# Decode cache feeding: latent pages split between the SP queue and GpSimd gathers, rotary rows all gathered, and an 18-slot page ring

A Trainium2 kernel in raw Bass, reviewed for correctness before it was run.

## The reference

~~~python
import jax, jax.numpy as jnp
from jax import lax
import numpy as np
D_MODEL = 1024
BATCH = 1
SEQ = 1024
DEPTH = 1
DEC_BATCH = 8
DEC_SEQ = 8
PAST_LEN = 4096
PAGE_SIZE = 128
MLA_HEADS = 8
NOPE_DIM = 64
ROPE_DIM = 32
V_DIM = 64
Q_LORA = 384
KV_LORA = 256
MLA_WIDTH = MLA_HEADS * V_DIM
MLA_SCALE = (NOPE_DIM + ROPE_DIM) ** -0.5
ROPE_THETA = 10000.0
Q_BLOCK = 128
CONV_DIM = D_MODEL // 2
CONV_WIDTH = 3
MEM_LEN = 256
X_HEADS = 4
X_HEAD_DIM = 128
X_WIDTH = X_HEADS * X_HEAD_DIM
X_SCALE = X_HEAD_DIM ** -0.5
N_BRANCH = 3
NORM_EPS = 1e-6
DEEPNORM_ALPHA = (2 * DEPTH) ** 0.25
DEEPNORM_BETA = (8 * DEPTH) ** -0.25
NEG_INF = -1e30
SPLIT_SIZES = (Q_LORA, KV_LORA, ROPE_DIM, MLA_WIDTH,
               CONV_DIM, CONV_DIM, CONV_DIM, CONV_DIM,
               X_WIDTH, X_WIDTH, N_BRANCH * D_MODEL)
IN_COLS = int(sum(SPLIT_SIZES))
SPLIT_POINTS = tuple(int(v) for v in np.cumsum(SPLIT_SIZES)[:-1])
kernel_name = "hybrid_mla_shortconv_memxattn_step"
def _rms_norm(x, g):
    xf = x.astype(jnp.float32)
    y = xf * lax.rsqrt(jnp.mean(xf * xf, axis=-1, keepdims=True) + NORM_EPS)
    return (y * g.astype(jnp.float32)).astype(x.dtype)
def _layer_norm(x, g, b):
    xf = x.astype(jnp.float32)
    mu = jnp.mean(xf, axis=-1, keepdims=True)
    var = jnp.mean(jnp.square(xf - mu), axis=-1, keepdims=True)
    y = (xf - mu) * lax.rsqrt(var + NORM_EPS)
    return (y * g.astype(jnp.float32) + b.astype(jnp.float32)).astype(x.dtype)
def _rope(x, pos):
    half = ROPE_DIM // 2
    inv_freq = ROPE_THETA ** (-jnp.arange(half, dtype=jnp.float32) * (2.0 / ROPE_DIM))
    ang = pos.astype(jnp.float32)[:, None] * inv_freq[None, :]
    shape = (ang.shape[0],) + (1,) * (x.ndim - 3) + (half,)
    cos = jnp.cos(ang).reshape(shape)
    sin = jnp.sin(ang).reshape(shape)
    xf = x.astype(jnp.float32)
    x1, x2 = xf[..., :half], xf[..., half:]
    return jnp.concatenate([x1 * cos - x2 * sin, x1 * sin + x2 * cos], axis=-1).astype(x.dtype)
def _project(h, pos, w_in, q_norm_g, kv_norm_g, w_uq, w_uk):
    b, s, _ = h.shape
    (c_q, c_kv, k_r, z_mla, conv_b, conv_c, conv_h, z_conv,
     q_x, z_x, gates) = jnp.split(h @ w_in, SPLIT_POINTS, axis=-1)
    q = (_rms_norm(c_q, q_norm_g) @ w_uq).reshape(b, s, MLA_HEADS, NOPE_DIM + ROPE_DIM)
    q_lat = jnp.einsum("bshn,chn->bshc", q[..., :NOPE_DIM], w_uk)
    q_rope = _rope(q[..., NOPE_DIM:], pos)
    c_kv = _rms_norm(c_kv, kv_norm_g)
    k_r = _rope(k_r, pos)
    pre = conv_c * conv_h
    q_x = q_x.reshape(b, s, X_HEADS, X_HEAD_DIM)
    return q_lat, q_rope, c_kv, k_r, z_mla, conv_b, pre, z_conv, q_x, z_x, gates
def _latent_attention(q_lat, q_rope, ckv, kr, q_pos, k_pos):
    scores = (jnp.einsum("bqhc,btc->bhqt", q_lat, ckv)
              + jnp.einsum("bqhr,btr->bhqt", q_rope, kr)).astype(jnp.float32) * MLA_SCALE
    mask = k_pos[None, :] <= q_pos[:, None]
    scores = jnp.where(mask, scores, NEG_INF)
    p = jax.nn.softmax(scores, axis=-1).astype(ckv.dtype)
    return jnp.einsum("bhqt,btc->bqhc", p, ckv)
def _mla_prompt(q_lat, q_rope, c_kv, k_r, w_uv):
    b, s = q_lat.shape[:2]
    nb = s // Q_BLOCK
    pos = jnp.arange(s, dtype=jnp.int32)
    def to_blocks(t):
        return jnp.moveaxis(t.reshape((b, nb, Q_BLOCK) + t.shape[2:]), 1, 0)
    def one_block(args):
        ql, qr, qp = args
        return _latent_attention(ql, qr, c_kv, k_r, qp, pos)
    o = lax.map(one_block, (to_blocks(q_lat), to_blocks(q_rope), pos.reshape(nb, Q_BLOCK)))
    o = jnp.moveaxis(o, 0, 1).reshape(b, s, MLA_HEADS, KV_LORA)
    return jnp.einsum("bshc,chv->bshv", o, w_uv).reshape(b, s, MLA_WIDTH)
def _mla_sample(q_lat, q_rope, c_kv_new, k_r_new, cache_ckv, cache_kr, layer, page_table, w_uv):
    b, s = q_lat.shape[:2]
    past = page_table.shape[1] * PAGE_SIZE
    k_pos = jnp.arange(past + s, dtype=jnp.int32)
    q_pos = past + jnp.arange(s, dtype=jnp.int32)
    def one_seq(args):
        pt, ql, qr, cn, kn = args
        ckv = jnp.concatenate([cache_ckv[layer, pt].reshape(past, KV_LORA), cn], axis=0)
        kr = jnp.concatenate([cache_kr[layer, pt].reshape(past, ROPE_DIM), kn], axis=0)
        return _latent_attention(ql[None], qr[None], ckv[None], kr[None], q_pos, k_pos)[0]
    o = lax.map(one_seq, (page_table, q_lat, q_rope, c_kv_new, k_r_new))
    return jnp.einsum("bshc,chv->bshv", o, w_uv).reshape(b, s, MLA_WIDTH)
def _short_conv(pre, prev, conv_w):
    s = pre.shape[1]
    full = jnp.concatenate([prev, pre], axis=1)
    out = sum(conv_w[k] * full[:, k:k + s] for k in range(CONV_WIDTH))
    return out, full[:, -(CONV_WIDTH - 1):]
def _mem_kv(mem, w_mk, w_mv):
    b, m, _ = mem.shape
    return ((mem @ w_mk).reshape(b, m, X_HEADS, X_HEAD_DIM),
            (mem @ w_mv).reshape(b, m, X_HEADS, X_HEAD_DIM))
def _cross_attention(q_x, mem_k, mem_v):
    b, s = q_x.shape[:2]
    scores = jnp.einsum("bshd,bmhd->bhsm", q_x, mem_k).astype(jnp.float32) * X_SCALE
    p = jax.nn.softmax(scores, axis=-1).astype(mem_v.dtype)
    return jnp.einsum("bhsm,bmhd->bshd", p, mem_v).reshape(b, s, X_WIDTH)
def _merge(h, y_mla, z_mla, y_conv, z_conv, y_x, z_x, gates,
           w_p_mla, w_p_conv, w_p_x, w_o, ln_g, ln_b):
    b, s, d = h.shape
    g = jax.nn.sigmoid(gates.astype(jnp.float32)).astype(h.dtype).reshape(b, s, N_BRANCH, d)
    m = (g[:, :, 0] * ((y_mla * jax.nn.silu(z_mla)) @ w_p_mla)
         + g[:, :, 1] * ((y_conv * jax.nn.silu(z_conv)) @ w_p_conv)
         + g[:, :, 2] * ((y_x * jax.nn.silu(z_x)) @ w_p_x))
    return _layer_norm(DEEPNORM_ALPHA * h + m @ w_o, ln_g, ln_b)
def setup_inputs(seed: int = 0) -> dict:
    key = jax.random.key(seed)
    ks = iter(jax.random.split(key, 32))
    def nrm(shape, scale=1.0):
        return jax.random.normal(next(ks), shape, jnp.float32) * scale
    n_pages = PAST_LEN // PAGE_SIZE
    n_used = DEC_BATCH * n_pages
    n_pool = n_used + n_used // 4
    page_table = jax.random.permutation(next(ks), n_pool)[:n_used].reshape(DEC_BATCH, n_pages).astype(jnp.int32)
    L = DEPTH
    return {
        "x_prompt": nrm((BATCH, SEQ, D_MODEL)),
        "x_sample": nrm((DEC_BATCH, DEC_SEQ, D_MODEL)),
        "mem_prompt": nrm((BATCH, MEM_LEN, D_MODEL)),
        "cache_ckv": nrm((L, n_pool, PAGE_SIZE, KV_LORA)),
        "cache_kr": nrm((L, n_pool, PAGE_SIZE, ROPE_DIM)),
        "cache_conv": nrm((L, DEC_BATCH, CONV_WIDTH - 1, CONV_DIM)),
        "cache_mem_k": nrm((L, DEC_BATCH, MEM_LEN, X_HEADS, X_HEAD_DIM)),
        "cache_mem_v": nrm((L, DEC_BATCH, MEM_LEN, X_HEADS, X_HEAD_DIM)),
        "page_table": page_table,
        "w_in": nrm((L, D_MODEL, IN_COLS), D_MODEL ** -0.5),
        "q_norm_g": 1.0 + nrm((L, Q_LORA), 0.01),
        "kv_norm_g": 1.0 + nrm((L, KV_LORA), 0.01),
        "w_uq": nrm((L, Q_LORA, MLA_HEADS * (NOPE_DIM + ROPE_DIM)), Q_LORA ** -0.5),
        "w_uk": nrm((L, KV_LORA, MLA_HEADS, NOPE_DIM), KV_LORA ** -0.5),
        "w_uv": nrm((L, KV_LORA, MLA_HEADS, V_DIM), KV_LORA ** -0.5),
        "conv_w": nrm((L, CONV_WIDTH, CONV_DIM), CONV_WIDTH ** -0.5),
        "w_mk": nrm((L, D_MODEL, X_WIDTH), D_MODEL ** -0.5),
        "w_mv": nrm((L, D_MODEL, X_WIDTH), D_MODEL ** -0.5),
        "w_p_mla": nrm((L, MLA_WIDTH, D_MODEL), MLA_WIDTH ** -0.5),
        "w_p_conv": nrm((L, CONV_DIM, D_MODEL), CONV_DIM ** -0.5),
        "w_p_x": nrm((L, X_WIDTH, D_MODEL), X_WIDTH ** -0.5),
        "w_o": nrm((L, D_MODEL, D_MODEL), DEEPNORM_BETA * D_MODEL ** -0.5),
        "ln_g": 1.0 + nrm((L, D_MODEL), 0.01),
        "ln_b": nrm((L, D_MODEL), 0.01),
    }
def reference(x_prompt, x_sample, mem_prompt, cache_ckv, cache_kr, cache_conv, cache_mem_k,
              cache_mem_v, page_table, w_in, q_norm_g, kv_norm_g, w_uq, w_uk, w_uv, conv_w,
              w_mk, w_mv, w_p_mla, w_p_conv, w_p_x, w_o, ln_g, ln_b):
    pos_p = jnp.arange(x_prompt.shape[1], dtype=jnp.float32)
    pos_s = PAST_LEN + jnp.arange(x_sample.shape[1], dtype=jnp.float32)
    hp, hs = x_prompt, x_sample
    ckv_p, kr_p, conv_p, memk_p, memv_p, ckv_s, kr_s, conv_s = [], [], [], [], [], [], [], []
    for l in range(DEPTH):
        (q_lat, q_rope, c_kv, k_r, z_mla, conv_b, pre, z_conv,
         q_x, z_x, gates) = _project(hp, pos_p, w_in[l], q_norm_g[l], kv_norm_g[l], w_uq[l], w_uk[l])
        y_mla = _mla_prompt(q_lat, q_rope, c_kv, k_r, w_uv[l])
        zero_prev = jnp.zeros((hp.shape[0], CONV_WIDTH - 1, CONV_DIM), pre.dtype)
        conv_out, conv_state = _short_conv(pre, zero_prev, conv_w[l])
        mem_k, mem_v = _mem_kv(mem_prompt, w_mk[l], w_mv[l])
        y_x = _cross_attention(q_x, mem_k, mem_v)
        hp = _merge(hp, y_mla, z_mla, conv_b * conv_out, z_conv, y_x, z_x, gates,
                    w_p_mla[l], w_p_conv[l], w_p_x[l], w_o[l], ln_g[l], ln_b[l])
        ckv_p.append(c_kv); kr_p.append(k_r); conv_p.append(conv_state)
        memk_p.append(mem_k); memv_p.append(mem_v)
        (q_lat, q_rope, c_kv, k_r, z_mla, conv_b, pre, z_conv,
         q_x, z_x, gates) = _project(hs, pos_s, w_in[l], q_norm_g[l], kv_norm_g[l], w_uq[l], w_uk[l])
        y_mla = _mla_sample(q_lat, q_rope, c_kv, k_r, cache_ckv, cache_kr, l, page_table, w_uv[l])
        conv_out, conv_state = _short_conv(pre, cache_conv[l], conv_w[l])
        y_x = _cross_attention(q_x, cache_mem_k[l], cache_mem_v[l])
        hs = _merge(hs, y_mla, z_mla, conv_b * conv_out, z_conv, y_x, z_x, gates,
                    w_p_mla[l], w_p_conv[l], w_p_x[l], w_o[l], ln_g[l], ln_b[l])
        ckv_s.append(c_kv); kr_s.append(k_r); conv_s.append(conv_state)
    return (hp, hs,
            jnp.stack(ckv_p), jnp.stack(kr_p), jnp.stack(conv_p),
            jnp.stack(memk_p), jnp.stack(memv_p),
            jnp.stack(ckv_s), jnp.stack(kr_s), jnp.stack(conv_s))
_drawn_inputs = setup_inputs
def setup_inputs(seed=0):
    import zlib
    import numpy as np
    out = dict(_drawn_inputs(seed))
    spreads = {}
    factors = {'cache_ckv': 8.0,
     'cache_kr': 8.0,
     'cache_mem_k': 4.407,
     'cache_mem_v': 3.513,
     'q_norm_g': 8.0,
     'kv_norm_g': 5.642,
     'w_uq': 3.374,
     'w_uk': 3.754,
     'w_p_x': 3.294,
     'ln_g': 5.643,
     'ln_b': 5.817}
    for name, (base, spread) in spreads.items():
        noise = np.random.default_rng([zlib.crc32(name.encode()), seed]).standard_normal(out[name].shape)
        drawn = base * np.exp(spread * noise) if base else spread * noise
        out[name] = __import__('jax').numpy.asarray(drawn.astype(out[name].dtype))
    for name, factor in factors.items():
        out[name] = (out[name] * factor).astype(out[name].dtype)
    return out
~~~

## The kernel before

This version passed the check below.

Parts that the change does not touch are left out, as marked.

~~~python
from contextlib import ExitStack
import numpy as np
import concourse.bass as bass
from concourse import mybir
F32 = mybir.dt.float32
F32R = mybir.dt.float32r
I32 = mybir.dt.int32
ALU = mybir.AluOpType
ACT = mybir.ActivationFunctionType
AX = mybir.AxisListType.X
P = 128
BANK = 512
TOP = 229344
D = 1024
KT = D // P
SEQ, DECB, DECS, MEM = 1024, 8, 8, 256
CONV_W = 3
NS = DECB * DECS
T = SEQ + NS
NPT = SEQ // P
NT = NPT + 1
PAST, PAGE = 4096, 128
NPAGES = PAST // PAGE
H, NOPE, ROPE, VD = 8, 64, 32, 64
QK = NOPE + ROPE
HALF = ROPE // 2
QL, KVL = 384, 256
QT, CT = QL // P, KVL // P
MLAW, CONVD, XH, XD = H * VD, D // 2, 4, 128
XW = XH * XD
LAT = QL + KVL + ROPE
MLA_SCALE = float(QK) ** -0.5
X_SCALE = float(XD) ** -0.5
EPS = 1e-6
ALPHA = 2.0 ** 0.25
NEG = -1e30
C_ZM = LAT
C_B = C_ZM + MLAW
C_C = C_B + CONVD
C_H = C_C + CONVD
C_ZC = C_H + CONVD
C_QX = C_ZC + CONVD
C_ZX = C_QX + XW
C_G = C_ZX + XW
KV_EARLY, KV_MID, DEC_SPACE = 2, 3, 61088
PIECES = [(0, 384), (384, 352), (736, 352)]
NP = len(PIECES)
# ... lines 48 to 51 left out
class Map:
    def __init__(self, nc, at):
        self.nc, self.at = nc, at
    def __call__(self, name, shape, dt=F32):
        n = 4
        for s in shape[1:]:
            n *= s
        t = self.nc.alloc_sbuf_tensor_at(name, shape, dt, offset=self.at)
        self.at += (n + 31) // 32 * 32
        return t
def project_latents(nc, ps, a, k, at):
    m = Map(nc, k["low"])
    xs, junk = m("p1_xs", [P, 2, D]), m("p1_junk", [P, QL])
    W = LAT + XW
    m = Map(nc, k["high"])
    RAW, CUT = 7, 256
    wr = m("p1_wr", [P, RAW, LAT])
    NW = 2 * KT
# ... lines 70 to 330 left out
HEAD_PARTS = (2, 0, 3, 1)
def make_qkv(nc, ps, a, k, at):
# ... lines 333 to 345 left out
    LAST = NPT
# ... lines 347 to 536 left out
BLOCKS = [3, 0, 2, 1]
def prompt_attention(nc, ps, a, k, at):
# ... lines 539 to 543 left out
    PR, PT, LAG = 8, 4, 3
    QB = 2 * P
# ... lines 546 to 552 left out
    NB = len(blocks)
    units = [(h, 2 * j + e) for h, j in blocks for e in range(2)]
    NU = len(units)
# ... lines 556 to 559 left out
    PAIRS = [[((0, 0), (0, 1)), ((0, 2), (0, 3))], [((1, 0), (2, 0))], [((2, 1), (2, 2))], [((3, 0), (3, 1))]]
# ... lines 561 to 566 left out
    ring = []
    for g in range(NB + LAG):
        ring += chunks(g - LAG)[:2] + turns(g) + chunks(g - LAG)[2:]
    place = {r: p for p, r in enumerate(ring)}
    chunk_no = {r: c for c, r in enumerate([r for r in ring if r[0] == "chunk"])}
# ... lines 572 to 578 left out
    with ExitStack() as c:
# ... lines 580 to 606 left out
        def _(pe):
# ... lines 608 to 659 left out
            behind = []
            for g in range(NB + LAG):
                if g < NB:
                    scores(2 * g)
                if not pairs(g - LAG):
                    scores(2 * g + 1)
                    for item in turns(g):
                        turn(item)
                for x, pair in enumerate(pairs(g - LAG)):
                    for item in pair:
                        turn_probs(item)
# ... lines 671 to 681 left out
        def _(act):
# ... lines 683 to 704 left out
            def keep_low(g):
# ... lines 706 to 709 left out
                nc.scalar.activation(low[:, g % 2, q0:QB], ps[VD:2 * VD, 6 + g % 2, q0:QB], ACT.Copy).then_inc(low_done, 1)
            for g in range(NB + LAG + 1):
                mine = [item for item in chunks(g - LAG) if chunk_no[item] % 2 == 0]
                if 1 <= g <= NB:
                    exp(2 * g - 1)
# ... lines 715 to 720 left out
                for item in mine[1:]:
                    keep(item)
                if g > LAG:
                    keep_low(g - LAG - 1)
        @block.vector
        def _(dve):
# ... lines 727 to 744 left out
            def recip(n):
                dve.wait_ge(exped, n + 1)
                if n >= PR:
                    dve.wait_ge(normed, n - PR + 1)
                dve.reciprocal(rec[:, n % PR:n % PR + 1], tot[:, n % PR:n % PR + 1]).then_inc(recd, 1)
            def join(g):
                h, j = blocks[g]
                q0 = 0 if j else P
                out = k["y_mla"][(h % 2) * VD:(h % 2 + 1) * VD, h // 2, j * QB:(j + 1) * QB]
                dve.wait_ge(low_done, g + 1)
                if q0:
                    dve.tensor_copy(out[:, 0:q0], ps[0:VD, 6 + g % 2, 0:q0])
                dve.tensor_tensor(out[:, q0:QB], ps[0:VD, 6 + g % 2, q0:QB], low[:, g % 2, q0:QB],
                                  ALU.add).then_inc(y_done, 1)
            for g in range(NB + LAG + 1):
                mine = [item for item in chunks(g - LAG) if chunk_no[item] % 2 == 1]
                if 1 <= g <= NB:
                    recip(2 * g - 2)
                if g < NB:
                    row_max(2 * g)
                for item in mine[:1]:
                    keep(item)
                if 1 <= g <= NB:
                    recip(2 * g - 1)
                if g < NB:
                    row_max(2 * g + 1)
                for item in turns(g):
                    lower(item)
                for item in mine[1:]:
                    keep(item)
                if g > LAG:
                    join(g - LAG - 1)
        @block.gpsimd
        def _(pool):
            for n in range(NU):
                w = (units[n][1] + 1) * P
                pool.wait_ge(recd, n + 1)
                nc.gpsimd.tensor_scalar(pr[:, n % PR, 0:w], pr[:, n % PR, 0:w], rec[:, n % PR:n % PR + 1], None,
                                        ALU.mult).then_inc(normed, 1)
G = NPAGES // 4
NG = DECB * G
S, LAG, AHEAD, NAT, NSC, RAWR, IN_FLIGHT = 4, G, 6, G + 11, G + 4, 8, 4
def decode_space(nc, k, at):
    e = {}
    m = Map(nc, at)
    e["qlat"], e["qrope"] = m("p5_qlat", [P, CT, DECB, H * DECS]), m("p5_qrope", [P, DECB, H * DECS])
    e["mask"] = m("p5_mask", [H * DECS, DECB, NS])
    e["pages"], e["rows"] = m("p5_pages", [P, DECB * NPAGES], I32), m("p5_rows", [P, NG], I32)
    e["row_in"] = m("p5_row_in", [P, 1])
    e["raw_r"] = m("p5_rawr", [P, RAWR, 4 * ROPE])
    e["end"] = k["top"] + 4 * QT * H * QK - 16 * NAT * KVL
    assert m.at <= e["end"]
    m = Map(nc, e["end"])
    e["raw_c"] = m("p5_rawc", [P, NAT, 4, KVL])
    e["raw_in"] = [k["sem"](f"p5_raw_in{j}") for j in range(NAT)]
    e["raw_r_in"] = [k["sem"](f"p5_raw_r_in{j}") for j in range(RAWR)]
    e["q_rows"] = Map(nc, k["q_rows_at"])("p5_q_rows", [P, 2, KVL // 32, H * DECS])
    e["q_in"] = [k["sem"](f"p5_q_in{j}") for j in range(2)]
    e["keys_done"] = k["sem"]("p5_keys_done")
    m = Map(nc, k["keys_at"])
    e["kT"], e["rT"] = m("p5_kT", [P, 2 * S, 4, KVL // 32, 32]), m("p5_rT", [P, 2 * S, 4, 32])
    return e
def key_slot(n):
    return (n + S) % (2 * S)
def turn_key_group(dve, e, n):
    s = n % NAT
    dve.wait_ge(e["raw_in"][s], 16 * (n // NAT + 1))
    return dve.transpose(e["kT"][:, key_slot(n)].rearrange("p a d w -> p (a d w)"),
                         e["raw_c"][:, s].rearrange("p a c -> p (a c)"))
def turn_rotary(dve, e, n):
    for x in (n, n + 1):
        dve.wait_ge(e["raw_r_in"][x % RAWR], (64 if x % 2 else 16) * (x // RAWR + 1))
    s, x = n % RAWR, key_slot(n)
    return dve.transpose(e["rT"][:, x:x + 2].rearrange("p x a w -> p (x a w)"),
                         e["raw_r"][:, s:s + 2, :].rearrange("p x w -> p (x w)"))
def load_queries(sp, k, e, b):
    for i in range(4):
        sp.dma_start(e["q_rows"][32 * i:32 * (i + 1), b % 2, :, :], k["q_kept"][b]).then_inc(e["q_in"][b % 2], 16)
def gather_pages(nc, a, e, n):
    x = n - IN_FLIGHT
    if x >= 0:
        nc.gpsimd.wait_ge(e["raw_in"][x % NAT], 16 * (x // NAT + 1))
    rows_in = a["cache_ckv"].rearrange("o n (p a) c -> (o n p) (a c)", a=4)
    nc.gpsimd.indirect_dma_start(e["raw_c"][:, n % NAT, :, :].rearrange("p a c -> p (a c)"), None, rows_in,
                                 bass.IndirectOffsetOnAxis(e["rows"][:, n:n + 1], 0),
                                 bounds_check=32 * a["cache_ckv"].shape[1] - 1).then_inc(e["raw_in"][n % NAT], 16)
def load_rotary(sp, a, e, regs, n):
    s = n % RAWR
    sp.load(regs, e["pages"][0:1, 4 * n:4 * n + 4])
    for j in range(4):
        page = sp.snap(regs[j], min_val=0, max_val=a["cache_kr"].shape[1] - 1)
        sp.dma_start(e["raw_r"][32 * j:32 * (j + 1), s, :],
                     a["cache_kr"][0, bass.ds(page, 1)].rearrange("o (p a) c -> (o p) (a c)", a=4)
                     ).then_inc(e["raw_r_in"][s], 16)
def gather_rotary(nc, a, e, n):
    rows_in = a["cache_kr"].rearrange("o n (p a) c -> (o n p) (a c)", a=4)
    nc.gpsimd.indirect_dma_start(e["raw_r"][:, n % RAWR, :], None, rows_in,
                                 bass.IndirectOffsetOnAxis(e["rows"][:, n:n + 1], 0),
                                 bounds_check=32 * a["cache_ckv"].shape[1] - 1).then_inc(e["raw_r_in"][n % RAWR], 16)
def cross_prompt(nc, ps, a, k, at, e):
    m = Map(nc, at)
    MT = MEM // P
    mem, memTh = k["mem"], m("p4_memTh", [P, KT, MEM], F32R)
    wuk, qlat, qrope = k["ukv"][:, 0], e["qlat"], e["qrope"]
    w = k["w_mk"], m("p4_w", [P, KT, XW])
    mkv = m("p4_mkv", [P, 2, MT, XW])
    kT = m("p4_kT", [P, XH, MEM])
    PR = 4
    pr, pt = m("p4_pr", [P, PR, MEM]), m("p4_pt", [P, 2, MT, BANK])
    wukT, qsT = m("p5_wukT", [NOPE, H, KVL]), m("p5_qsT", [NOPE, H, NS])
    nmax, tot, rec = m("p4_nmax", [P, PR]), m("p4_tot", [P, PR]), m("p4_rec", [P, PR])
    assert m.at <= k["dec_at"]
    m = Map(nc, e["end"])
    memTl = m("p4_memTl", [P, KT, MEM], F32R)
    wh, wl = m("p4_wh", [P, 2, KT, XW], F32R), m("p4_wl", [P, 2, KT, XW], F32R)
    assert m.at <= TOP - 4 * 2 * CT * H * VD
    KV_BANK, LAT_BANK, KT_BANK = ((7, 4), (5, 6)), (1, 2), (0, 3)
    units = [(4 * b + i, h) for b in range(NPT // 4) for h in range(XH) for i in range(4)]
    NU = len(units)
    with ExitStack() as c:
        sem = lambda n: k["sem"]("p4_" + n)
        w_got, out = sem("w_got"), k["stored"][1]
        got, pages_in, rows_done = sem("got"), sem("pages_in"), sem("rows_done")
        q_turned, q_kept, uk_turned, uk_kept = sem("q_turned"), sem("q_kept"), sem("uk_turned"), sem("uk_kept")
        lat_done, lat_kept = sem("lat_done"), sem("lat_kept")
        turned, kv_done, kv_kept = sem("turned"), sem("kv_done"), sem("kv_kept")
        mh_done, ml_done, wh_done, wk_low, wv_low = (sem("mh_done"), sem("ml_done"), sem("wh_done"), sem("wk_low"),
                                                     sem("wv_low"))
        k_turned, kt_done = sem("k_turned"), sem("kt_done")
        scored, maxed, exped, recd = sem("scored"), sem("maxed"), sem("exped"), sem("recd")
        normed, p_turned, pt_done = sem("normed"), sem("p_turned"), sem("pt_done")
        o_done, y_kept, q_stored = sem("o_done"), sem("y_kept"), sem("q_stored")
        block = c.enter_context(nc.Block())
        @block.sync
        def _(sp):
            sp.dma_start(e["pages"][:, :], a["page_table"].rearrange("(o b) n -> o (b n)", o=1)
                         .broadcast_to((P, DECB * NPAGES))).then_inc(pages_in, 16)
            sp.dma_start(e["row_in"][:, :], a["row_in"]).then_inc(pages_in, 16)
            sp.dma_start(w[1][:, :, :], a["w_mv"][0].rearrange("(t p) n -> p t n", p=P)).then_inc(w_got, 16)
            sp.dma_start(e["mask"][:, :, :], a["new_mask"]).then_inc(got, 16)
            sp.wait_ge(pages_in, 32)
            regs = [sp.alloc_register(f"early_page{j}") for j in range(4)]
            sp.wait_ge(lat_kept, 1)
            for t in range(CT):
                for z in range(4):
                    sp.dma_start(k["q_kept"][:, :, 4 * t + z, :].rearrange("b r w -> r b w"),
                                 qlat[32 * z:32 * (z + 1), t, :, :]).then_inc(q_stored, 16)
            for n in range(1, RAWR, 2):
                load_rotary(sp, a, e, regs, n)
            sp.wait_ge(q_stored, 16 * 4 * CT)
            for b in range(2):
                load_queries(sp, k, e, b)
            sp.wait_ge(kv_kept, 4)
            sp.dma_start(a["new_mem_k"][0, 0].rearrange("(t p) h d -> p t (h d)", p=P), mkv[:, 0]).then_inc(out, 16)
            sp.dma_start(a["new_mem_v"][0, 0].rearrange("(t p) h d -> p t (h d)", p=P), mkv[:, 1]).then_inc(out, 16)
            sp.wait_ge(got, 16)
            sp.wait_ge(out, 32)
        @block.tensor
        def _(pe):
            for t in range(KT):
                for j in range(MT):
                    last = pe.transpose(ps[:, t // 2, (t % 2) * MEM + j * P:(t % 2) * MEM + (j + 1) * P],
                                        mem[:, j, t * P:(t + 1) * P], k["ident"][:, :])
                if t % 2:
                    last.then_inc(turned, 1)
            def memory(kind, low, chunks):
                for t in chunks:
                    if t % 2 == 0:
                        pe.wait_ge(ml_done, 4 if kind else t // 2 + 1)
                    pe.wait_ge(low, t + 1)
                    for n, (x, w) in enumerate(((memTh, wh), (memTh, wl), (memTl, wh))):
                        for j in range(MT):
                            last = pe.matmul(ps[:, KV_BANK[kind][j], :], x[:, t, j * P:(j + 1) * P], w[:, kind, t, :],
                                             start=(t == 0 and n == 0), stop=(t == KT - 1 and n == 2))
                            if t == KT - 1 and n == 2:
                                last.then_inc(kv_done, 1)
            memory(0, wk_low, range(4))
            pe.wait_ge(ml_done, 1)
            for h in range(H):
                last = pe.transpose(ps[0:QK, 0, h * NS:(h + 1) * NS], k["q_s"][:, h * QK:(h + 1) * QK],
                                    k["ident"][0:NS, 0:NS])
            last.then_inc(q_turned, 1)
            for t in range(CT):
                for j in range(H // 2):
                    last = pe.transpose(ps[:, 5 + t, j * P:(j + 1) * P], wuk[:, t, j * P:(j + 1) * P], k["ident"][:, :])
            last.then_inc(uk_turned, 1)
            memory(0, wk_low, range(4, KT))
            pe.wait_ge(uk_kept, 1)
            memory(1, wv_low, range(2))
            pe.wait_ge(q_kept, 1)
# ... lines 935 to 1030 left out
        def _(dve):
# ... lines 1032 to 1060 left out
            dve.wait_ge(pages_in, 32)
            for j in range(4):
                part = slice(32 * j, 32 * (j + 1))
                last = dve.tensor_scalar(e["rows"][part, :], e["pages"][part, :].rearrange("p (n z) -> p n z", z=4)[:, :, j],
                                         32.0, e["row_in"][part, :], ALU.mult, ALU.add)
            last.then_inc(rows_done, 1)
            dve.wait_ge(lat_done, 1)
            for t in range(CT):
                last = dve.tensor_copy(by_seq(qlat[:, t]),
                                       ps[:, LAT_BANK[t], :].rearrange("p (h b w) -> p h b w", b=DECB, w=DECS))
            last.then_inc(lat_kept, 1)
            dve.wait_ge(k_turned, 1)
            for j in range(2):
                last = dve.tensor_copy(kT[:, 2 * j:2 * j + 2, :].rearrange("p h w -> p (h w)"), ps[:, KT_BANK[j], :])
            last.then_inc(kt_done, 1)
            for n in range(NU + 1):
                if n < NU:
                    dve.wait_ge(scored, n + 1)
                    if n >= PR:
                        dve.wait_ge(exped, n - PR + 1)
                    dve.tensor_reduce(nmax[:, n % PR:n % PR + 1], ps[:, n % 3, 0:MEM], AX, ALU.max,
                                      negate=True).then_inc(maxed, 1)
                if n:
                    q = (n - 1) % PR
                    dve.wait_ge(exped, n)
                    if n > PR:
                        dve.wait_ge(normed, n - PR)
                    dve.reciprocal(rec[:, q:q + 1], tot[:, q:q + 1]).then_inc(recd, 1)
                    dve.wait_ge(recd, n)
                    dve.tensor_scalar(pr[:, q, :], pr[:, q, :], rec[:, q:q + 1], None, ALU.mult).then_inc(normed, 1)
                if n >= NU - 4 * S and n % 4 == 2:
                    x = (n - NU + 4 * S) // 4
                    turn_key_group(dve, e, x)
                    if x % 2:
                        turn_rotary(dve, e, x - 1).then_inc(e["keys_done"], 1)
        @block.gpsimd
        def _(pool):
            for t in range(KT):
                pool.wait_ge(wh_done, KT + t + 1)
                nc.gpsimd.tensor_tensor(wl[:, 1, t, :], w[1][:, t, :], f32(wh[:, 1, t, :]), ALU.subtract).then_inc(wv_low, 1)
            pool.wait_ge(rows_done, 1)
            for n in range(0, RAWR, 2):
                gather_rotary(nc, a, e, n)
            pool.wait_ge(kv_done, 4)
            for n in range(NAT):
                gather_pages(nc, a, e, n)
X_EARLY = [(0, t) for t in range(3, KT)] + [(1, t) for t in range(KT - 1)] + [(0, t) for t in range(3)]
X_LATE = [(1, KT - 1)]
def load_mem(sp, a, kv, b, done):
    for j, name in enumerate(("cache_mem_k", "cache_mem_v")):
        sp.dma_start(kv[:, j], a[name][0, b].rearrange("(t p) h d -> p t (h d)", p=P)).then_inc(done, 16)
def load_x(sp, k, late, part, t):
    sp.dma_start(f32((late["xh"], late["xl"])[part][:, t, :]), k["x_kept"][part][:, t, :]).then_inc(k["x_back"], 16)
def late_space(nc, k, e, at, dec_at):
    late = {}
    m = Map(nc, k["kv_at"])
    late["kv"] = m("p6_kv_early", [P, KV_EARLY, 2, MEM // P, XW])
    assert m.at <= k["dec_at"]
    m = Map(nc, at)
    late["q"] = m("p6_q", [P, DECB, XH, P // XH])
    assert m.at <= at + 4 * (2 * NT * ROPE + CT * NS + NS + KVL) == dec_at
    m = Map(nc, dec_at)
    late["kv_mid"] = m("p6_kv_mid", [P, KV_MID, 2, MEM // P, XW])
    late["kv_rest"] = m.at
    x_at = TOP - 8 * KT * T
    m = Map(nc, x_at)
    late["xh"], late["xl"] = m("p7_xh", [P, KT, T], F32R), m("p7_xl", [P, KT, T], F32R)
    def x_free(part, t):
        lo = x_at + 4 * T * (part * KT + t) - e["end"]
        slots = range(lo // (16 * KVL), min((lo + 4 * T - 1) // (16 * KVL), NAT - 1) + 1)
        return max(max(n for n in range(NG) if n % NAT == s) for s in slots) + 1
    late["x_free"] = x_free
    return late
def decode_attention(nc, ps, a, k, at, e, late):
    R = H * DECS
    HK = BANK // 2
    NB = KVL // 32
    raw_c, raw_r, raw_in, raw_r_in = e["raw_c"], e["raw_r"], e["raw_in"], e["raw_r_in"]
    qlat, qrope, mask, wuv = e["qlat"], e["qrope"], e["mask"], k["ukv"][:, 1]
    q_rows, q_in = e["q_rows"], e["q_in"]
    kT, rT = e["kT"], e["rT"]
    m = Map(nc, at + 8 * S * P * (NB + 1))
    sc, zero = m("p5_sc", [P, NSC, HK]), m("p5_zero", [P, HK])
    sn = m("p5_sn", [R, 2, NS])
    pt = m("p5_pt", [P, 2, 2, 2, P])
    ptn = m("p5_ptn", [NS, 2, R])
    gmax, nmax, mh = m("p5_gmax", [P, 2, G + 2]), m("p5_nmax", [P, 2]), m("p5_mh", [P, 2])
    tots, tot, rec = m("p5_tots", [P, 2, G + 1]), m("p5_tot", [P, 2]), m("p5_rec", [P, 2])
    tlow, tsum = m("p5_tlow", [R, 2]), m("p5_tsum", [R, 2])
    on, pair_id = m("p5_on", [P, KVL]), m("p5_pair_id", [P, R])
    oT = m("p5_oT", [P, CT, H, NS])
    SIDE = 4
    def probs_at(p):
        return 5 + p // 2 % 2, pt[:, p // 2 % 2]
    def acc(b):
        return 0 if b == DECB - 1 else 7
    assert m.at <= k["kv_at"]
    with ExitStack() as c:
        sem = lambda n: k["sem"]("p5_" + n)
        keys_done, scored, s_done = e["keys_done"], sem("scored"), sem("s_done")
        side_turned, side_kept, cleared = sem("side_turned"), sem("side_kept"), sem("cleared")
        upper, shifted, low_max, maxed, exped = (sem("upper"), sem("shifted"), sem("low_max"), sem("maxed"),
                                                 sem("exped"))
        tot_done, tot_shift, tot_sum, rec_low, recd = (sem("tot_done"), sem("tot_shift"), sem("tot_sum"),
                                                       sem("rec_low"), sem("recd"))
        p_turned, pt_done, pv_done = sem("p_turned"), sem("pt_done"), sem("pv_done")
        o_normed, o_turned, o_placed = sem("o_normed"), sem("o_turned"), sem("o_placed")
        y_done, q6_clear = sem("y_done"), sem("q6_clear")
        block = c.enter_context(nc.Block())
        item = lambda b, g: b * (G + 1) + g
        @block.sync
        def _(sp):
            regs = [sp.alloc_register(f"page{j}") for j in range(4)]
            for n in range(RAWR + 1, NG, 2):
                sp.wait_ge(keys_done, (n - RAWR) // 2 + 1)
                load_rotary(sp, a, e, regs, n)
                b = n // G
                if n % G == 3 and b >= 2:
                    sp.wait_ge(scored, (b - 1) * G // S)
                    load_queries(sp, k, e, b)
                b, late_by = divmod(n - (NG - G - 3), 6)
                if 0 <= b < KV_EARLY and not late_by:
                    load_mem(sp, a, late["kv"][:, b], b, k["kv_early"][b])
            mid = list(range(KV_EARLY, KV_EARLY + KV_MID))
            for part, t in X_EARLY:
                if mid and late["x_free"](part, t) > NG - LAG:
                    sp.wait_ge(scored, NG // S)
                    for b in mid:
                        load_mem(sp, a, late["kv_mid"][:, b - KV_EARLY], b, k["kv_early"][b])
                    mid = []
                sp.wait_ge(pv_done, late["x_free"](part, t))
                load_x(sp, k, late, part, t)
        @block.tensor
        def _(pe):
            def turn_side(j):
                if j:
                    pe.wait_ge(side_kept, j)
                pe.wait_ge(exped, j * (G + 1) + 1)
                last = pe.transpose(ps[0:NS, SIDE, 0:R], sn[:, j % 2, :], k["ident"][0:R, 0:R])
                if 0 < j < DECB - 1:
                    last = turn_out(j - 1)
                last.then_inc(side_turned, 1)
            def turn_out(b):
                pe.wait_ge(o_normed, b + 1)
                for t in range(CT):
                    last = pe.matmul(ps[:, SIDE, (1 + t) * R:(2 + t) * R], on[:, t * P:(t + 1) * P], pair_id[:, :],
                                     start=True, stop=True)
                return last
            def scores(n, part):
                b, new = n // G, n % G == G - S
                x = key_slot(n)
                cols = lambda i, f: ps[f * R:(f + 1) * R, i, 0:S * 64].rearrange("p (x w a) -> p x a w", x=S, a=2)
                if 0 in part:
                    pe.wait_ge(q_in[b % 2], 64 * (b // 2 + 1))
                    pe.wait_ge(s_done, item(b, n % G))
                    pe.wait_ge(keys_done, n // 2 + 2)
                for d in part:
                    for f in range(2):
# ... lines 1219 to 1236 left out
            def turn_probs(p):
# ... lines 1238 to 1240 left out
                for w in range(4):
                    last = pe.transpose(ps[:, probs_at(p)[0], w * P:(w + 1) * P], sc[:, (p + w // 2) % NSC, w % 2:HK:2],
                                        k["ident"][:, :])
                last.then_inc(p_turned, 1)
            def values(n):
# ... lines 1246 to 1253 left out
                for f in range(2):
                    for e in range(2):
                        last = pe.matmul(ps[e * R:(e + 1) * R, to, 0:KVL], held[:, n % 2, f, e * R:(e + 1) * R],
                                         raw_c[:, n % NAT, 2 * e + f, :], start=(g == 0 and f == 0 and e == 1),
                                         stop=(g == G - 1 and f == 1))
                last.then_inc(pv_done, 1)
            def pair(p):
                values(p)
                values(p + 1)
            pe.wait_ge(cleared, 1)
            for n in range(0, NG, S):
                p = n - LAG
                if p >= 0 and p % G == 0:
                    scores(n, range(NB // 2))
# ... lines 1268 to 1278 left out
            turn_side(DECB - 1)
            turn_probs(NG - G)
            for p in range(NG - G, NG, 2):
                if p + 2 < NG:
                    turn_probs(p + 2)
                pair(p)
                if p == NG - G:
                    pe.wait_ge(side_kept, DECB)
                    turn_out(DECB - 2).then_inc(o_turned, 1)
# ... lines 1288 to 1299 left out
        def _(act):
# ... lines 1301 to 1307 left out
            def probs(p):
                bank, held = probs_at(p)
                act.wait_ge(p_turned, p // 2 + 1)
                if p >= 4:
                    act.wait_ge(pv_done, p - 2)
                nc.scalar.activation(held.rearrange("p g f w -> p (g f w)"), ps[:, bank, :],
                                     ACT.Copy).then_inc(pt_done, 1)
            def exps(b, g):
# ... lines 1316 to 1318 left out
                r = R if g < 0 else P
                x = sn[:, b % 2, :] if g < 0 else sc[:, (b * G + g) % NSC, :]
                nc.scalar.activation(x, x, ACT.Exp, bias=nmax[0:r, b % 2:b % 2 + 1],
                                     accum_out=tots[0:r, b % 2, g + 1:g + 2]).then_inc(exped, 1)
            def finish(b):
                act.wait_ge(pv_done, (b + 1) * G)
                act.wait_ge(recd, b + 1)
                nc.scalar.activation(on[:, :], ps[:, acc(b), 0:KVL], ACT.Copy,
# ... lines 1327 to 1345 left out
        def _(dve):
            def keys(n):
# ... lines 1348 to 1350 left out
                turn_key_group(dve, e, n + 1)
                turn_rotary(dve, e, n).then_inc(keys_done, 1)
            def keep_scores(n):
                b, g = n // G, n % G
                it = item(b, g)
                dve.wait_ge(scored, n // S + 1)
                if n >= NSC:
                    dve.wait_ge(p_turned, (n - NSC) // 2 + 1)
                if g == 0 and b >= 2:
                    dve.wait_ge(maxed, b - 1)
                by_row = lambda x: x.rearrange("p (i w) -> p i w", i=4)
                src = ps[:, 0:4, n % S * 64:(n % S + 1) * 64]
                dve.tensor_tensor_reduce(by_row(sc[:, n % NSC, :]), src, by_row(zero[:, :]), 1.0, -3e38, ALU.add, ALU.max,
                                         gmax[:, b % 2, g:g + 1]).then_inc(s_done, 1)
                if g == G - 1:
# ... lines 1366 to 1386 left out
            def probs(p):
                bank, held = probs_at(p)
                dve.wait_ge(p_turned, p // 2 + 1)
                dve.wait_ge(pv_done, p - 2)
                dve.tensor_copy(held.rearrange("p g f w -> p (g f w)"), ps[:, bank, :]).then_inc(pt_done, 1)
            def total(b):
# ... lines 1393 to 1410 left out
            def finish(b):
                dve.wait_ge(pv_done, (b + 1) * G)
                dve.wait_ge(recd, b + 1)
                dve.tensor_scalar(on[:, :], ps[:, acc(b), 0:KVL], rec[:, b % 2:b % 2 + 1], None, ALU.mult).then_inc(o_normed, 1)
# ... lines 1415 to 1418 left out
                last.then_inc(o_placed, 1)
            dve.memset(zero[:, :], 0.0)
            dve.tensor_copy(pair_id[0:R, :], k["ident"][0:R, 0:R])
            dve.tensor_copy(pair_id[R:P, :], k["ident"][R:P, R:P])
            dve.memset(tots[:, :, :], 0.0).then_inc(cleared, 1)
            dve.wait_ge(cleared, 1)
            keys(S)
            for n in range(0, NG, S):
                p = n - LAG
                if p >= 0 and p % G == S:
                    total(p // G)
                for x in range(n, n + S):
                    keep_scores(x)
                for x in (n + AHEAD, n + AHEAD + 2):
                    if x < NG:
                        keys(x)
            side(DECB - 1)
            for p in range(NG - G, NG, 2):
                probs(p)
                if p == NG - G:
                    finish(DECB - 2)
                if p == NG - G + 2:
                    place_out(DECB - 2)
                if p == NG - G + 4:
                    total(DECB - 1)
            finish(DECB - 1)
            place_out(DECB - 1)
            dve.wait_ge(pv_done, NG)
            q6 = late["q"]
            dve.memset(q6[:, :, :, :], 0.0).then_inc(q6_clear, 1)
            dve.wait_ge(q6_clear, 1)
            for h in range(XH):
                dve.tensor_copy(q6[:, :, h, 0:DECS], k["qx_s"][:, h, :].rearrange("p (b s) -> p b s", s=DECS))
            dve.wait_ge(y_done, 1)
            src = ps[0:VD, 2, :].rearrange("p (j z w) -> p j z w", z=2, w=NS)
            for z in range(2):
                dve.tensor_copy(k["y_mla"][z * VD:(z + 1) * VD, :, SEQ:T], src[:, :, z, :])
        @block.gpsimd
        def _(pool):
            for n in range(-2 * S, NG, S):
                for x in range(n + NAT - LAG, n + NAT - LAG + S):
                    if NAT <= x < NG:
                        pool.wait_ge(pv_done, x - NAT + 1)
                        gather_pages(nc, a, e, x)
                for x in range(n + AHEAD + RAWR, n + AHEAD + RAWR + S, 2):
                    if RAWR <= x < NG:
                        pool.wait_ge(keys_done, (x - RAWR) // 2 + 1)
                        gather_rotary(nc, a, e, x)
def merge_jobs():
    jobs = []
    for br, z0 in ((1, C_ZC), (2, C_ZX), (0, C_ZM)):
        for j in range(4):
            if br == 1:
                jobs += [("c", br, j, C_C + j * P), ("h", br, j, C_H + j * P), ("b", br, j, C_B + j * P)]
            jobs.append(("z", br, j, z0 + j * P))
        gates = [("gate", br, d, C_G + br * D + d * P) for d in range(KT)]
        projs = [("proj", br, d, d * P) for d in range(KT)]
        jobs += gates + projs if br == 0 else [job for pair in zip(gates, projs) for job in pair]
    return jobs
UK, RAW, HL, ST, EARLY = 4, 4, 6, 8, 4
def merge_units(jobs):
    return [(j, u) for j, job in enumerate(jobs) for u in range(1 if job[0] == "proj" else 2)]
def merge_space(nc, k, at, late):
    e = {}
    m = Map(nc, at)
    e["mt_at"] = m.at
    e["mt"] = m("p7_mt", [P, KT, T])
    e["u_at"] = m.at
    e["uh"], e["ul"] = m("p7_uh", [P, 4, T], F32R), m("p7_ul", [P, 4, T], F32R)
    e["stage"] = m("p7_stage", [P, ST, PIECES[0][1]])
    e["st"] = m("p7_st", [P, 4, 2 + 2 * DECB])
    e["wr"] = m("p7_wr", [P, RAW, UK, P])
    e["pt_at"] = m.at + 4 * EARLY * UK * P
    e["wh"], e["wl"] = m("p7_wh", [P, HL, UK, P], F32R), m("p7_wl", [P, HL, UK, P], F32R)
    e["cc"], e["ccT"] = m("p7_cc", [2 * DECB, CONVD]), m("p7_ccT", [P, 4, 2 * DECB])
    e["cw"] = m("p7_cw", [P, CONV_W, 4])
    e["x_at"] = TOP - 8 * KT * T
    assert m.at <= e["x_at"]
    e["xh"], e["xl"] = late["xh"], late["xl"]
    e["kv_early"], e["kv_mid"], e["kv_rest"], e["q"] = late["kv"], late["kv_mid"], late["kv_rest"], late["q"]
    e["spare_at"] = m.at
    assert m.at + 4 * XD * 2 + 96 <= e["x_at"]
    e["w_got"] = [k["sem"](f"p7_w_in{j}") for j in range(RAW)]
    e["wh_done"], e["wl_done"] = k["sem"]("p7_wh_done"), k["sem"]("p7_wl_done")
    return e
def w_in_unit(a, jobs, unit):
# ... lines 1505 to 1508 left out
def cross_decode(nc, ps, a, k, at, e):
    m = Map(nc, e["kv_rest"])
    FIRST = KV_EARLY + KV_MID
# ... lines 1512 to 1515 left out
    MT = MEM // P
    R = P // XH
# ... lines 1518 to 1679 left out
def merge(nc, ps, a, k, e):
# ... lines 1681 to 1708 left out
    NU, NPC = len(units), len(pieces)
    TAIL = next(g for g, (n, _) in enumerate(pieces) if jobs[n][:2] == ("proj", 0))
    WO = 2 * KT
# ... lines 1712 to 2031 left out
def hybrid_step(nc, a):
    with ExitStack() as c:
        ps = c.enter_context(nc.psum_tensor("ps", [P, 8, BANK], F32))
        keep = Map(nc, (nc.sbuf_base + 63) // 32 * 32)
        sems = []
        def sem(name):
            sems.append(nc.alloc_semaphore(name=name))
# ... lines 2039 to 2043 left out
        stored = [c.enter_context(nc.semaphore(f"stored{j}")) for j in range(5)]
        kv_early = [c.enter_context(nc.semaphore(f"kv_early{b}")) for b in range(KV_EARLY + KV_MID)]
        x_back = c.enter_context(nc.semaphore("x_back"))
        k = {"ident": keep("ident", [P, P]), "sem": sem, "stored": stored, "kv_early": kv_early, "x_back": x_back}
        k["x_kept"] = [nc.dram_tensor(f"x_kept{j}", [P, KT, T], F32).ap() for j in range(2)]
        k["q_kept"] = nc.dram_tensor("q_kept", [DECB, 32, KVL // 32, H * DECS], F32).ap()
# ... lines 2050 to 2086 left out
def tables():
    pos = np.zeros((NT, P), np.float32)
    pos[:NPT] = np.arange(SEQ, dtype=np.float32).reshape(NPT, P)
    pos[NPT, :NS] = np.tile(PAST + np.arange(DECS, dtype=np.float32), DECB)
# ... lines 2091 to 2105 left out
_INS = ["x_prompt", "x_sample", "mem_prompt", "cache_ckv", "cache_kr", "cache_conv", "cache_mem_k", "cache_mem_v",
        "page_table", "w_in", "q_norm_g", "kv_norm_g", "w_uq", "w_uk", "w_uv", "conv_w", "w_mk", "w_mv", "w_p_mla",
        "w_p_conv", "w_p_x", "w_o", "ln_g", "ln_b"]
_OUTS = [("y_p", (1, SEQ, D)), ("y_s", (DECB, DECS, D)), ("new_ckv_p", (1, 1, SEQ, KVL)),
# ... lines 2110 to 2112 left out
def kernel(**inputs):
# ... lines 2114 to 2119 left out
    for name, x in arrays.items():
        a[name] = nc.dram_tensor(name, x.shape, mybir.dt.from_np(x.dtype), kind="ExternalInput").ap()
    for name, shape in _OUTS:
        a[name] = nc.dram_tensor(name, shape, F32, kind="ExternalOutput").ap()
# ... lines 2124 to 2127 left out
~~~

## The change

The latent cache pages are the large transfers of the decode phase. Odd page groups now go out as four page copies each from the SP queue, while even groups remain GpSimd indirect gathers, so the two issuers share the work. The small rotary rows all become GpSimd gathers. The page ring goes from 19 to 18 slots, so a slot always belongs to one issuer and its semaphore always rises by 64 (SP) or 16 (gather) per use.

~~~diff
--- before.py
+++ after.py
@@ -782,9 +782,9 @@
                 nc.gpsimd.tensor_scalar(pr[:, n % PR, 0:w], pr[:, n % PR, 0:w], rec[:, n % PR:n % PR + 1], None,
                                         ALU.mult).then_inc(normed, 1)
 G = NPAGES // 4
 NG = DECB * G
-S, LAG, AHEAD, NAT, NSC, RAWR, IN_FLIGHT = 4, G, 6, G + 11, G + 4, 8, 4
+S, LAG, AHEAD, NAT, NSC, RAWR, IN_FLIGHT = 4, G, 6, G + 10, G + 4, 8, 4
 def decode_space(nc, k, at):
     e = {}
     m = Map(nc, at)
     e["qlat"], e["qrope"] = m("p5_qlat", [P, CT, DECB, H * DECS]), m("p5_qrope", [P, DECB, H * DECS])
@@ -807,36 +807,36 @@
 def key_slot(n):
     return (n + S) % (2 * S)
 def turn_key_group(dve, e, n):
     s = n % NAT
-    dve.wait_ge(e["raw_in"][s], 16 * (n // NAT + 1))
+    dve.wait_ge(e["raw_in"][s], (64 if n % 2 else 16) * (n // NAT + 1))
     return dve.transpose(e["kT"][:, key_slot(n)].rearrange("p a d w -> p (a d w)"),
                          e["raw_c"][:, s].rearrange("p a c -> p (a c)"))
 def turn_rotary(dve, e, n):
     for x in (n, n + 1):
-        dve.wait_ge(e["raw_r_in"][x % RAWR], (64 if x % 2 else 16) * (x // RAWR + 1))
+        dve.wait_ge(e["raw_r_in"][x % RAWR], 16 * (x // RAWR + 1))
     s, x = n % RAWR, key_slot(n)
     return dve.transpose(e["rT"][:, x:x + 2].rearrange("p x a w -> p (x a w)"),
                          e["raw_r"][:, s:s + 2, :].rearrange("p x w -> p (x w)"))
 def load_queries(sp, k, e, b):
     for i in range(4):
         sp.dma_start(e["q_rows"][32 * i:32 * (i + 1), b % 2, :, :], k["q_kept"][b]).then_inc(e["q_in"][b % 2], 16)
 def gather_pages(nc, a, e, n):
-    x = n - IN_FLIGHT
+    x = n - 2 * IN_FLIGHT
     if x >= 0:
         nc.gpsimd.wait_ge(e["raw_in"][x % NAT], 16 * (x // NAT + 1))
     rows_in = a["cache_ckv"].rearrange("o n (p a) c -> (o n p) (a c)", a=4)
     nc.gpsimd.indirect_dma_start(e["raw_c"][:, n % NAT, :, :].rearrange("p a c -> p (a c)"), None, rows_in,
                                  bass.IndirectOffsetOnAxis(e["rows"][:, n:n + 1], 0),
                                  bounds_check=32 * a["cache_ckv"].shape[1] - 1).then_inc(e["raw_in"][n % NAT], 16)
-def load_rotary(sp, a, e, regs, n):
-    s = n % RAWR
+def load_pages(sp, a, e, regs, n):
+    s = n % NAT
     sp.load(regs, e["pages"][0:1, 4 * n:4 * n + 4])
     for j in range(4):
-        page = sp.snap(regs[j], min_val=0, max_val=a["cache_kr"].shape[1] - 1)
-        sp.dma_start(e["raw_r"][32 * j:32 * (j + 1), s, :],
-                     a["cache_kr"][0, bass.ds(page, 1)].rearrange("o (p a) c -> (o p) (a c)", a=4)
-                     ).then_inc(e["raw_r_in"][s], 16)
+        page = sp.snap(regs[j], min_val=0, max_val=a["cache_ckv"].shape[1] - 1)
+        sp.dma_start(e["raw_c"][32 * j:32 * (j + 1), s, :, :].rearrange("p a c -> p (a c)"),
+                     a["cache_ckv"][0, bass.ds(page, 1)].rearrange("o (p a) c -> (o p) (a c)", a=4)
+                     ).then_inc(e["raw_in"][s], 16)
 def gather_rotary(nc, a, e, n):
     rows_in = a["cache_kr"].rearrange("o n (p a) c -> (o n p) (a c)", a=4)
     nc.gpsimd.indirect_dma_start(e["raw_r"][:, n % RAWR, :], None, rows_in,
                                  bass.IndirectOffsetOnAxis(e["rows"][:, n:n + 1], 0),
@@ -888,10 +888,10 @@
             for t in range(CT):
                 for z in range(4):
                     sp.dma_start(k["q_kept"][:, :, 4 * t + z, :].rearrange("b r w -> r b w"),
                                  qlat[32 * z:32 * (z + 1), t, :, :]).then_inc(q_stored, 16)
-            for n in range(1, RAWR, 2):
-                load_rotary(sp, a, e, regs, n)
+            for n in range(1, NAT, 2):
+                load_pages(sp, a, e, regs, n)
             sp.wait_ge(q_stored, 16 * 4 * CT)
             for b in range(2):
                 load_queries(sp, k, e, b)
             sp.wait_ge(kv_kept, 4)
@@ -1098,12 +1098,12 @@
             for t in range(KT):
                 pool.wait_ge(wh_done, KT + t + 1)
                 nc.gpsimd.tensor_tensor(wl[:, 1, t, :], w[1][:, t, :], f32(wh[:, 1, t, :]), ALU.subtract).then_inc(wv_low, 1)
             pool.wait_ge(rows_done, 1)
-            for n in range(0, RAWR, 2):
+            for n in range(RAWR):
                 gather_rotary(nc, a, e, n)
             pool.wait_ge(kv_done, 4)
-            for n in range(NAT):
+            for n in range(0, NAT, 2):
                 gather_pages(nc, a, e, n)
 X_EARLY = [(0, t) for t in range(3, KT)] + [(1, t) for t in range(KT - 1)] + [(0, t) for t in range(3)]
 X_LATE = [(1, KT - 1)]
 def load_mem(sp, a, kv, b, done):
@@ -1170,11 +1170,11 @@
         item = lambda b, g: b * (G + 1) + g
         @block.sync
         def _(sp):
             regs = [sp.alloc_register(f"page{j}") for j in range(4)]
-            for n in range(RAWR + 1, NG, 2):
-                sp.wait_ge(keys_done, (n - RAWR) // 2 + 1)
-                load_rotary(sp, a, e, regs, n)
+            for n in range(NAT + 1 - NAT % 2, NG, 2):
+                sp.wait_ge(pv_done, n - NAT + 1)
+                load_pages(sp, a, e, regs, n)
                 b = n // G
                 if n % G == 3 and b >= 2:
                     sp.wait_ge(scored, (b - 1) * G // S)
                     load_queries(sp, k, e, b)
@@ -1456,12 +1456,12 @@
         @block.gpsimd
         def _(pool):
             for n in range(-2 * S, NG, S):
                 for x in range(n + NAT - LAG, n + NAT - LAG + S):
-                    if NAT <= x < NG:
+                    if NAT <= x < NG and x % 2 == 0:
                         pool.wait_ge(pv_done, x - NAT + 1)
                         gather_pages(nc, a, e, x)
-                for x in range(n + AHEAD + RAWR, n + AHEAD + RAWR + S, 2):
+                for x in range(n + AHEAD + RAWR, n + AHEAD + RAWR + S):
                     if RAWR <= x < NG:
                         pool.wait_ge(keys_done, (x - RAWR) // 2 + 1)
                         gather_rotary(nc, a, e, x)
 def merge_jobs():
~~~

## The check

The check is the build for the chip, then a run in the instruction-level simulator with its race detector on. The run must end, and the outputs must be finite and agree with the reference within bounds. The ways it can end:

A. it passes
B. a data race: two accesses to the same memory (SBUF, PSUM or DRAM) that nothing orders, a PSUM bank conflict among them
C. a semaphore race: a wait that different increments can meet, or an increment or clear that is not ordered with a wait and can change what the wait sees
D. deadlock or hang: instructions wait on each other for ever, whether the build finds the cycle, the simulator stops, or the run times out
E. NaN or inf turns up in an output or on the way
F. wrong values: finite, but they differ from the reference by more than the check allows
G. a read of memory that was never written or still holds another tile's data, or an access out of bounds
H. the build refuses the kernel: no space, an operand or instruction that the hardware rules do not allow, or a check of the builder such as low-precision accumulation
I. the chip stops the program with an error

## The review, before the run

**Early page loads against the memory projection (least trusted).**
- `raw_c` starts at `e["end"]` and takes 18 × 4096 = 73728 bytes per partition.
- `cross_prompt` opens another map at the same address, `m = Map(nc, e["end"])`. It holds `memTl` (8192 bytes), `wh` (32768) and `wl` (32768), again 73728. Every page slot lies on a live operand of the memory projection.
- The old code wrote pages only from Pool, behind `pool.wait_ge(kv_done, 4)`, which is the last read of these operands. The even gathers keep that wait.
- The odd loads replace `load_rotary` on SP, whose target `raw_r` lies below `e["end"]`. SP has waited only on `pages_in` and `sp.wait_ge(lat_kept, 1)`. Its wait on `kv_kept` comes after the loads.

Does `lat_kept` imply `kv_done` 4?
- DVE raises `lat_kept` after `lat_done`. PE runs `memory(1, wv_low, range(2))`, then `pe.wait_ge(q_kept, 1)`. The next lines are hidden, but that wait leads naturally into the latent-query matmuls.
- Value chunks 2 to 7 must still follow the wait, since only chunks 0 and 1 precede it. Unless `lat_done` is held back behind all of them, SP is released while they are pending.

Overlaps, by offset from `e["end"]`:
- Slot 1 (4096–8192) is `memTl` chunks 4–7.
- Slot 7 (28672–32768) is `wh[:, 1]` chunks 2–3.
- Slot 9 is `wh[:, 1]` chunks 6–7.
- Slots 15 and 17 are `wl[:, 1]` chunks 2–3 and 6–7, which Pool writes and PE reads.

Nothing visible orders these DMA writes against the matmul reads or Pool's subtraction. SP does not even wait for `q_stored` first. Six chunks of six 512-column matmuls leave time for a real collision, which would also corrupt `new_mem_v`. The detector should report the race before any comparison.

**Semaphore counts.** With NAT = 18, slot parity equals group parity. Odd slots gain 4 × 16 = 64 per use and `turn_key_group` waits for 64 per use; even slots gain and wait 16. `gather_pages` looks back 8 groups, an even distance, so it waits on a gathered slot. Rotary slots now all take one gather of 16, and `turn_rotary` waits 16. Safe.

**Ring reuse in decode.** SP starts at n = 19 and waits `pv_done` ≥ n − 17, so group n − 18 has been consumed by PE. DVE's key transpose of that group came earlier through `keys_done`. Pool covers 18, 20, …, 62 and SP covers 19, 21, …, 63; none is missed or doubled.

**Deadlock.** DVE iteration n turns keys up to n + 9, which needs `pv_done` n − 8. PE reached that in iteration n − 4. Queries for sequence b load at n = 8b + 3 after `pv_done` 8b − 14, while PE has reached 8b − 8 before it scores that sequence. An odd rotary gather waits for the same `keys_done` value as its even partner. No cycle found.

**Space.** The end of `raw_c` stays fixed and its start moves up 4096 bytes. The projection operands fill the same 73728 bytes, so the assert against `TOP - 4 * 2 * CT * H * VD` appears met with equality. `x_free` stays non-empty for all 15 early entries; (1, 6) lands on slot 17.

**Late loads.** The first entry, (0, 3), now covers slots 6–7 and waits for 62, so the `kv_mid` loads move ahead of every x load. They still wait for all scores. This costs overlap, and no new conflict is visible.

**Shapes and bounds.** Each page copy is 32 partitions × 1024 floats from a bounded page register, with matching row order. `pages` is waited for before `sp.load`. Numerics do not change.

**GpSimd load.** Eight rotary gathers now start without throttling, against four before. This is a small capacity doubt.

Chances: A 8, B 80, C 3, D 2, E 1, F 3, G 1, H 1, I 1.

Forecast: B.

## The result

The version failed with a data race.

~~~text
RaceCondition: Single-core race (core 0)
WRITE(p5_rawc_4569) without proper synchronization with prior op READ(p4_memTl_4584) which is PE instruction #2169, but this WRITE is only synchronized with PE instructions through #2156. The current op is SDMA packets on HWDGE queue of SP (qSPDynamicHW) engines 0,1,2,3,4,5,6,7,8,9,10,11,12,13,14,15 (#68 on engine 0).
Prior Instruction I-5052 :  PE Matmult out=[dt.float32@ps_set+2560:[[4096, 128], [1, 512]]] in=[dt.float32r@p4_wh_4585_set+7168:[[8192, 128], [1, 512]], dt.float32r@p4_memTl_4584_set+1536:[[2048, 128], [1, 128]]] start_tensor_calc=False stop_tensor_calc=False tile_size=(128, 128) tile_position=(0, 0) 
Current Instruction I-4611 :  SP DMACopy out=[dt.float32@p5_rawc_4569_set+1024:[[18432, 32], [1, 1024]], R64[SP_bcreg0_lo:SP_bcreg0_hi]] in=[dt.float32@cache_ckv_set:R[SP_tmp_4609][[1024, 32], [1, 1024]], R64[SP_bcreg0_lo:SP_bcreg0_hi]] queue=qSPDynamicHW mode=Copy oob_is_err=True cce_op=AluOpType.bypass single_packet=False ant_dge_precooked=True  update:S[p5_raw_in1]+=16
~~~

## The repair

A later version passed the same check. Against the failing version:

~~~diff
--- before.py
+++ after.py
@@ -883,18 +883,19 @@
             sp.dma_start(w[1][:, :, :], a["w_mv"][0].rearrange("(t p) n -> p t n", p=P)).then_inc(w_got, 16)
             sp.dma_start(e["mask"][:, :, :], a["new_mask"]).then_inc(got, 16)
             sp.wait_ge(pages_in, 32)
             regs = [sp.alloc_register(f"early_page{j}") for j in range(4)]
             sp.wait_ge(lat_kept, 1)
             for t in range(CT):
                 for z in range(4):
                     sp.dma_start(k["q_kept"][:, :, 4 * t + z, :].rearrange("b r w -> r b w"),
                                  qlat[32 * z:32 * (z + 1), t, :, :]).then_inc(q_stored, 16)
+            sp.wait_ge(kv_done, 4)
             for n in range(1, NAT, 2):
                 load_pages(sp, a, e, regs, n)
             sp.wait_ge(q_stored, 16 * 4 * CT)
             for b in range(2):
                 load_queries(sp, k, e, b)
             sp.wait_ge(kv_kept, 4)
             sp.dma_start(a["new_mem_k"][0, 0].rearrange("(t p) h d -> p t (h d)", p=P), mkv[:, 0]).then_inc(out, 16)
             sp.dma_start(a["new_mem_v"][0, 0].rearrange("(t p) h d -> p t (h d)", p=P), mkv[:, 1]).then_inc(out, 16)
             sp.wait_ge(got, 16)
~~~

## Why

**Shared bytes.** `decode_space` places `e["raw_c"]` at `e["end"]`. `cross_prompt` opens a second map there with `m = Map(nc, e["end"])` for `memTl`, `wh` and `wl`. With 18 slots, `raw_c` has 18 × 1024 = 18432 floats per partition, the row step in the tool's `[[18432, 32], [1, 1024]]`. The three operands also need 2048 + 8192 + 8192 = 18432 floats, so page slots and live operands coincide.

**The write.** The change put `for n in range(1, NAT, 2):` / `load_pages(sp, a, e, regs, n)` into the SP block. Its first trip is n = 1, slot 1, floats 1024 to 2047. The message agrees: the output starts at `p5_rawc_4569_set+1024` and the update is `S[p5_raw_in1]+=16`. The output has no partition offset, so this is copy j = 0 of four. The other loads into slot 1, n = 19, 37 and 55, belong to `decode_attention`, which is written later.

**The read.** The matmul reads `p4_wh` at 7168 = 4096 + 6 × 512 and `p4_memTl` at 1536 = 6 × 256. It writes at 2560 = 5 × 512, which is bank 5. That is kind 1, chunk t = 6, the pair `(memTl, wh)`, j = 0. Floats 1536 to 1663 lie inside slot 1, on partitions that the copy also writes.

**The missing order.** Before the loads, SP waits only for `pages_in` and `sp.wait_ge(lat_kept, 1)`. `lat_kept` comes from DVE after `dve.wait_ge(lat_done, 1)`, and so tells SP about PE only up to some earlier point. The tool puts that point at #2156; the read is #2169. The wait on `kv_kept` stands after the loads, too late to help. The old SP loads here wrote `raw_r`, which lies below `e["end"]` by the assert. The old page gathers all ran on Pool behind `pool.wait_ge(kv_done, 4)`. Moving the odd groups to SP left that wait behind.

**The repair.** It adds one line, `sp.wait_ge(kv_done, 4)`, before the loop. `memory` raises `kv_done` once per j on the last product of chunk 7, two per kind and four in all. Matmuls complete in program order, so a count of 4 means every product of both kinds has finished reading.

It also covers the producers, because PE waits for `ml_done` and for the `low` semaphore before using a chunk. Pool's subtraction into `wl[:, 1]` raises `wv_low`, the semaphore passed as `low` for kind 1. This is a real cure: no write to the ring is now issued until the operands are dead. The wait stands after the `q_kept` stores, so those still start early.

The rest of the change is untouched by the repair and passed with it: NAT of 18, the 64 and 16 counts, the all-gather rotary path, the look-back of `2 * IN_FLIGHT`, and the `pv_done` waits in decode.

**Not settled.** The message names one pair. It does not show which other slots would have raced, why chunk 6 was the read reported, or whether any value was changed. The PE lines that raise `lat_done` are left out, so the instruction numbered #2156 cannot be identified.

## On a chip

Yes, it could do harm: the Trainium skill's page "Trainium Architecture — The Big Picture" calls unsynchronised concurrent access to the same memory a real hazard, and nothing but a semaphore holds the SP queue's copy back from PE. A copy that landed early would replace the small low part `memTl` with cache values and spoil `new_mem_v` and what uses it. Whether it lands early is a matter of timing that nothing shown measures.

## The review in hindsight

The forecast was right and so was the cause. The deciding step was to place `raw_c` and the `cross_prompt` operands at the same `e["end"]`, and then to ask which wait had guarded that region before: `pool.wait_ge(kv_done, 4)`, kept for the even gathers and absent on SP. The overlap it listed first, slot 1 on `memTl` chunks 4–7, is the pair the tool reports.

One flaw is the size of the window. "Six chunks of six 512-column matmuls leave time for a real collision" treats all of chunks 2 to 7 as unordered. Between #2156 and #2169 there are only 12 instructions. Four of them are the earlier matmuls of chunk 6, if its matmuls are issued without a break. If the left-out calls take the chunks in ascending order, chunks 2 and 3 were finished by the point that SP knew of. The listed conflicts on slots 7 and 15 would then be ordered, leaving slots 1, 9 and 17. The place of `lat_done` is left out, so the text could not have counted this, but it could have said that the window might be shorter.

## What to carry to other kernels

When a transfer moves from one issuing engine to another, list the waits that stood before it on the old engine and find each one, or something that implies it, on the new. Check every fixed-address map for other maps that cover any of the same bytes, and work out in bytes which slots fall on which live operands. A wait on a semaphore from the middle of another engine's program says nothing about what that engine does after that point, so check that the release of a reused buffer comes after the last access of every engine that touches it.
